# A change to a kernel

A Trainium2 kernel in raw Bass. Each change is traced through the code before it is run; then its result is given, and at the end why.

## The inputs

From the reference program:

~~~python
D_MODEL = 1024
BATCH = 1
SEQ = 1024
DEPTH = 1
DEC_BATCH = 8
DEC_SEQ = 4
PAST_LEN = 1024
PAGE_SIZE = 128
HEAD_DIM = 64
NSA_HEADS = 8
NSA_GROUPS = 2
NSA_HPG = NSA_HEADS // NSA_GROUPS
RET_HEADS = 4
RET_DK = 64
RET_DV = 64
MEM_HEADS = 4
N_MEM = 256
CMP_BLK = 32
CMP_STRIDE = 16
CMP_HID = 256
SLC_BLK = 64
N_SEL = 16
WINDOW = 512
Q_BLK = 128
RET_CHUNK = 128
N_EXPERTS = 32
TOP_K = 4
D_FF = 1024
SWIGLU_LIMIT = 7.0
SWIGLU_ALPHA = 1.702
MOE_BLK = 128
EPS = 1e-6
NEG = -1e30
BIG = 1e9
ROPE_BASE = 10000.0
SLC_RATIO = SLC_BLK // CMP_STRIDE
CMP_OVL = CMP_BLK // CMP_STRIDE - 1
NSA_Q_COLS = NSA_HEADS * HEAD_DIM
NSA_KV_COLS = 2 * NSA_GROUPS * HEAD_DIM
NSA_GATE_COLS = 3 * NSA_HEADS
RET_QK_COLS = RET_HEADS * RET_DK
RET_V_COLS = RET_HEADS * RET_DV
MEM_Q_COLS = MEM_HEADS * HEAD_DIM
SPLIT_SIZES = (NSA_Q_COLS, NSA_KV_COLS, NSA_KV_COLS, NSA_KV_COLS, NSA_GATE_COLS,
               RET_QK_COLS, RET_QK_COLS, RET_V_COLS, RET_V_COLS, MEM_Q_COLS)
~~~

The reference program's inputs, by name, type and shape:

~~~text
x_prompt: float32 [1, 1024, 1024]
x_sample: float32 [8, 4, 1024]
mem_prompt: float32 [1, 256, 1024]
cache_cmp_kv: float32 [1, 80, 128, 2, 2, 64]
cache_slc_kv: float32 [1, 80, 128, 2, 2, 64]
cache_win_kv: float32 [1, 8, 512, 2, 2, 64]
state_ret: float32 [1, 8, 4, 64, 64]
cache_mem_kv: float32 [1, 8, 256, 2, 4, 64]
page_table: int32 [8, 8]
norm1_g: float32 [1, 1024]
w_in: float32 [1, 1024, 2584]
q_norm_g: float32 [1, 64]
k_norm_cmp_g: float32 [1, 64]
k_norm_slc_g: float32 [1, 64]
k_norm_win_g: float32 [1, 64]
cmp_pe_k: float32 [1, 32, 64]
cmp_w1_k: float32 [1, 2048, 256]
cmp_w2_k: float32 [1, 256, 64]
cmp_pe_v: float32 [1, 32, 64]
cmp_w1_v: float32 [1, 2048, 256]
cmp_w2_v: float32 [1, 256, 64]
ret_norm_g: float32 [1, 64]
mem_norm_g: float32 [1, 1024]
w_mem_kv: float32 [1, 1024, 512]
mem_q_norm_g: float32 [1, 64]
mem_k_norm_g: float32 [1, 64]
w_out: float32 [1, 1024, 1024]
norm2_g: float32 [1, 1024]
w_router: float32 [1, 1024, 32]
b_router: float32 [1, 32]
w_up: float32 [1, 32, 1024, 2048]
b_up: float32 [1, 32, 2048]
w_down: float32 [1, 32, 1024, 1024]
b_down: float32 [1, 32, 1024]
~~~

## The kernel

This version passes the check below. Parts that the changes do not touch are left out, as marked.

~~~python
import concourse.bass as bass
from concourse import mybir
from contextlib import ExitStack
ALU = mybir.AluOpType
ACT = mybir.ActivationFunctionType
AX = mybir.AxisListType
F32 = mybir.dt.float32
BF16 = mybir.dt.bfloat16
I32 = mybir.dt.int32
P = 128
D = 1024
KC = D // P
S = 1024
PT = S // P
DB, QS = 8, 4
SR = DB * QS
T = S + SR
NT = PT + 1
HD = 64
G, HPG = 2, 4
NMEM = 256
MT = NMEM // P
IN = 2584
# ... lines 24 to 26 left out
NCMP = 63
HID = 256
PAGES, PAGE = 8, 128
POOL_PAGES = (1, 4, 7)
ACT_PAGES = (2, 5)
WIN = 512
NE, TOPK, FF = 32, 4, 1024
# ... lines 34 to 46 left out
def shape_tables():
# ... lines 48 to 87 left out
    ds = np.zeros((P, 4, SR))
# ... lines 89 to 94 left out
    for half in range(2):
# ... lines 96 to 117 left out
    for names in (early, late + tuple(n for n in tab if n not in early + late)):
        cols, off = [], 0
# ... lines 120 to 133 left out
def rows(t):
    return SR if t == PT else P
def bc(ap, n):
    return ap.unsqueeze(2).broadcast_to([ap.shape[0], ap.shape[1], n])
SRC = [(8, 1), (0, 4), (4, 4)]
SP_PAGES = [pg for pg in range(PAGES) if pg not in POOL_PAGES + ACT_PAGES]
def load_pages(k, eng, gi, sequences, pages, semaphore):
# ... lines 141 to 156 stand in the diff
    for jt in range(4):
        eng.dma_start(rows_of[:, jt].rearrange("p a (r d) -> p r a d", r=2)[:, r], prompt[:, jt, r]).then_inc(semaphore[0], 16)
def phase_project(nc, k):
    i, o, at, C = k.i, k.o, k.at, k.C
    NA = NT + MT
    REST = (IN - 2048) // 4
    SL = [(0, 512), (512, 512), (1024, 512), (1536, 512), (2048, 368), (2416, 168)]
    slices = lambda t: SL if t < NT else [(0, 512)] if t < NA - 1 else [(0, 256), (256, 256)]
    zs = lambda t: 6 * min(t, NT) + max(t - NT, 0) + (t == NA)
    pg = lambda t: 4 * min(t, NT) + max(t - NT, 0)
    with ExitStack() as ctx:
        sb = lambda n, s, d=F32: ctx.enter_context(nc.sbuf_tensor(n, s, d))
        ps = lambda n, s, d=F32: ctx.enter_context(nc.psum_tensor(n, s, d))
        sem = k.sem
# ... lines 171 to 180 left out
        sTm = k.buT[:].rearrange("p (h n) -> p h n", h=4)
# ... lines 182 to 187 left out
        xT = [ps(f"xTp{j}", [P, 4, P]) for j in range(2)]
# ... lines 189 to 195 left out
        s_x = sem("x_loaded")
# ... lines 197 to 204 left out
        s_out = [sem(f"z_stored{j}") for j in range(2)]
        s_dc, s_g0 = sem("project_dve_chain"), sem("gains_ready")
        s_gr, s_gt = sem("gain_rows_loaded"), sem("gain_rows_turned")
# ... lines 208 to 217 left out
        def _(sp):
            def load_x(t):
                if t >= 1:
                    sp.wait_ge(s_xs, t)
                sp.dma_start(xb[:rows(t), :], xsrc(t)).then_inc(s_x, 16)
            wv = i["w_in"][0].rearrange("(c p) n -> p c n", p=P)
            def load_w(n):
                c0, cn = SL[n]
                sp.dma_start(w[:, :, c0:c0 + cn], wv[:, :, c0:c0 + cn]).then_inc(s_w[n], 16)
# ... lines 227 to 231 left out
            with nc.allow_non_contiguous_dma(reason="gain vectors, small"):
                sp.dma_start(gx[:, 1, :], i["mem_norm_g"].rearrange("l (c p) -> p (l c)", p=P)).then_inc(s_c, 16)
                for j, n in enumerate(("q_norm_g", "mem_q_norm_g")):
                    for half in range(2):
                        sp.dma_start(gq[64 * half:64 * half + 64, j:j + 1], i[n].rearrange("l d -> d l")).then_inc(s_c, 16)
            load_w(2)
            sp.dma_start(C[:, P:], i["tables_a"][:, P:]).then_inc(s_c, 16)
            for j, n in enumerate(("k_norm_slc_g", "k_norm_win_g", "mem_k_norm_g")):
                sp.dma_start(ghead[:, j, :], i[n].broadcast_to([P, HD])).then_inc(s_c, 16)
            sp.dma_start(k.tok[:], i["tokens"]).then_inc(s_c, 16)
            sp.dma_start(k.pages[:], i["page_table"].rearrange("(o b) p -> o (b p)", o=1)).then_inc(s_c, 16)
# ... lines 243 to 312 left out
        def _(pe):
            ident = C[:, at["ident"]]
# ... lines 315 to 347 left out
            def project_sample():
# ... lines 349 to 359 left out
                for c in range(KC):
                    for n in range(4):
                        c0 = 2048 + REST * n
# ... lines 363 to 436 left out
        def _(act):
# ... lines 438 to 470 left out
            def evict_sample():
# ... lines 472 to 482 left out
                for n in range(4):
                    c0 = 2048 + REST * n
# ... lines 485 to 537 left out
        def _(dve):
# ... lines 539 to 558 left out
            def norm(t):
# ... lines 560 to 563 left out
                nc.vector.tensor_scalar(hss[:R, 0, :], hss[:R, 0, :], 1.0 / HD, EPS, ALU.mult, ALU.add).then_inc(s_hms, 1)
# ... lines 565 to 585 left out
                if t >= 1:
                    dve.wait_ge(s_pt, pg(t))
# ... lines 588 to 601 left out
            def retention(t):
                dve.wait_ge(s_sT, t + 1)
                nc.vector.tensor_tensor(sTm, sTp[:], C[:, at["dmaskT"]].rearrange("p (h n) -> p h n", h=4), ALU.mult).then_inc(s_sTm, 1)
# ... lines 605 to 616 left out
            dve.wait_ge(s_gt, 1)
# ... lines 618 to 620 left out
            for t in range(NA):
                if t == 1:
                    dve.wait_ge(s_c, 16 * 11)
                    nc.vector.tensor_scalar(gq[:], gq[:], HD ** -0.5, None, ALU.mult).then_inc(s_g0, 1)
# ... lines 625 to 632 left out
                if 1 <= t <= PT:
                    retention(t - 1)
# ... lines 635 to 648 stand in the diff
        w2 = sb("w2", [P, 2, 2, HD])
# ... lines 650 to 663 stand in the diff
        raw, sq, rt = sb("kc_raw", [P, 252]), sb("kc_sq", [P, 252]), sb("kc_rt", [P, 252])
        tp = [ps(f"ctp{j}", [P, 4, P]) for j in range(3)]
        acc = [ps(f"cacc{j}", [P, 512]) for j in range(2)]
        ret_o = [t[:SR, 0, :].rearrange("p (i n) -> p i n", i=2) for t in tp[1:]]
        kcp, vcp, bp = ps("kcp", [P, 512]), ps("vcp", [P, 512]), ps("cbp", [P, 512])
        s_w = [k.s_key_w, sem("value_weights_loaded")]
        s_s, s_x, s_xo = sem("cmp_small_loaded"), k.s_pairs, k.s_pool_pairs
        s_xa = [None] + [sem(f"act_pairs_loaded{j}") for j in range(2)]
        s_t, s_te = sem("pairs_transposed"), [sem("pairs_evicted_dve"), sem("pairs_evicted_act")]
        s_b, s_be = sem("pe_bias_done"), sem("pe_bias_evicted")
        s_m, s_g = sem("hidden_done"), sem("gelu_done")
        s_k, s_v = sem("kc_done"), sem("vc_done")
# ... lines 676 to 680 left out
        s_sg, s_rms, s_rrt, s_st, s_out, s_gt = (sem("silu_sigmoid"), sem("ret_mean_square"), sem("ret_root"), sem("state_updated"),
                                           sem("state_stored"), sem("gates_ready_ret"))
# ... lines 683 to 701 stand in the diff
            sp.dma_start(B[:, 0:first_b], i["tables_b"][:, 0:first_b]).then_inc(s_tb, 16)
            for done, value in k.z_stored:
                sp.wait_ge(done, value)
            sp.dma_start(gain[:], i["ret_norm_g"].broadcast_to([P, HD])).then_inc(s_gn, 16)
            for m in range(2):
                sp.dma_start(st[:, m], dram_state(i["state_ret"])[:, m]).then_inc(s_l, 16)
            load_pages(k, sp, 1, (1, 2, 3), SP_PAGES, s_x)
            sp.dma_start(B[:, first_b:], i["tables_b"][:, first_b:]).then_inc(k.s_tables_b, 16)
            for j, n in enumerate(("k", "v")):
                sp.dma_start(w2[:, j], i[f"cmp_w2_{n}"][0].rearrange("(c p) d -> p c d", p=P)).then_inc(s_s, 16)
# ... lines 712 to 745 stand in the diff
                    act.dma_start(rest_w[:], wv[:, 12:16]).then_inc(s_w[1], 16)
                    for R, ts in ((P, slice(0, PT)), (SR, slice(PT, NT))):
# ... lines 748 to 762 stand in the diff
                    nc.scalar.activation(sq[:, :nn], raw[:, :nn], ACT.Square).then_inc(s_sq, 1)
                    act.wait_ge(s_ms, gi + 1)
                    nc.scalar.activation(rt[:, :nn], rt[:, :nn], ACT.Sqrt).then_inc(s_rt, 1)
                    if gi == 1:
# ... lines 767 to 775 stand in the diff
            def retention():
                pe.wait_ge(s_l, 32)
                pe.wait_ge(s_q, 1)
                pe.wait_ge(s_rm, 1)
                for e in range(2):
                    pe.wait_ge(s_te[e], done_by(3, e))
# ... lines 782 to 788 left out
                for h in range(4):
                    b = 64 * (h % 2)
                    mm = nc.tensor.matmul(ret_d[h // 2][b:b + 64, :], k.kz[:SR, h * 64:h * 64 + 64], vz[:, h].rearrange("p b e -> p (b e)"),
                                          start=True, stop=True)
                mm.then_inc(s_rd, 1)
            for h in range(4):
                b = 64 * (h % 2)
# ... lines 796 to 827 stand in the diff
                            pe.wait_ge(s_be, 1)
                        for jj in range(16):
                            q = 32 * (jj % 4)
# ... lines 831 to 858 stand in the diff
                    if kv == 0:
                        pe.wait_ge(s_st, 1)
                        if gi >= 1:
                            pe.wait_ge(s_kc, gi)
                        for g in range(G):
                            for hh in range(2):
                                mm = nc.tensor.matmul(kcp[64 * g:64 * g + 64, :nb * NCMP].rearrange("p (b n) -> p b n", n=NCMP),
                                                      w2[:, 0, hh, :], h4(hh)[:, g], start=(hh == 0), stop=(hh == 1))
                        mm.then_inc(s_k, 1)
                    else:
# ... lines 869 to 875 left out
                        mm.then_inc(s_v, 1)
# ... lines 877 to 883 left out
        def _(dve):
# ... lines 885 to 890 left out
            def sample_operands():
# ... lines 892 to 897 left out
                for h in range(4):
                    last = nc.vector.tensor_tensor(vz[:, h], k.rvs[:, h * 64:h * 64 + 64].unsqueeze(1).broadcast_to([SR, DB, HD]),
                                                   bc(B[:SR, at["ofrow"]], HD), ALU.mult)
                last.then_inc(s_q, 1)
                dve.wait_ge(s_rs, 1)
                dm = B[:SR, at["dmaskTs"]].rearrange("p (i a n) -> p a i n", a=2, i=2)
# ... lines 904 to 919 stand in the diff
                    last = nc.vector.tensor_copy(k.oret[:SR, PT, :].rearrange("p (i a e) -> p a i e", i=2, a=2)[:, a], ret_o[a][:])
                last.then_inc(s_rc, 1)
                dve.wait_ge(s_rd, 1)
                for m in range(2):
                    f = st[:, m].rearrange("p b e -> p (b e)")
                    last = nc.vector.scalar_tensor_tensor(out=f, in0=f, scalar=C[:, at["decay"]][:, 2 + m:3 + m], in1=ret_d[m][:],
                                                          op0=ALU.mult, op1=ALU.add)
                last.then_inc(s_st, 1)
            def mean_squares():
                for R, ts, a, b in parts:
# ... lines 930 to 932 left out
                    nc.vector.tensor_scalar(ms[:R, a:b], ms[:R, a:b], 1.0 / HD, EPS, ALU.mult, ALU.add).then_inc(s_rms, 1)
            def gates():
                dve.wait_ge(s_sg, 2)
                dve.wait_ge(s_gn, 16)
                for R, ts, a, b in parts:
                    hv = lambda x: x[:R, ts].rearrange("p t (h d) -> p (t h) d", d=64)
                    link(nc.vector.tensor_tensor(k.rg[:R, ts], k.rg[:R, ts], silu[:R, ts], ALU.mult))
                    last = nc.vector.tensor_tensor(hv(k.rg), hv(k.rg), gain[:R].unsqueeze(1).broadcast_to([R, b - a, HD]), ALU.mult)
                last.then_inc(s_gt, 1)
            def normalise():
                dve.wait_ge(s_rrt, 1)
                for R, ts, a, b in parts:
                    hv = lambda x: x[:R, ts].rearrange("p t (h d) -> p (t h) d", d=64)
                    link(nc.vector.reciprocal(ms[:R, a:b], ms[:R, a:b]))
# ... lines 947 to 962 stand in the diff
                    nc.vector.tensor_copy(bias[:, 2 * kv:2 * kv + 2], bp[:, HID * kv:HID * kv + 2]).then_inc(s_be, 1)
# ... lines 964 to 971 stand in the diff
                if op == "S" and kv == 1:
                    dve.wait_ge(s_v, gi + 1)
                    nc.vector.tensor_copy(k.vc[:, b0:b0 + nb, :], vcp[:NCMP, :nb * P].rearrange("p (b x) -> p b x", b=nb)).then_inc(s_vc, 1)
                if op == "N":
# ... lines 976 to 981 left out
def phase_prompt(nc, k):
# ... lines 983 to 985 left out
    UNITS = []
# ... lines 987 to 1018 left out
    with ExitStack() as ctx:
        sb = lambda n, s, d=F32: ctx.enter_context(nc.sbuf_tensor(n, s, d))
        ps = lambda n, s, d=F32: ctx.enter_context(nc.psum_tensor(n, s, d))
        sem = k.sem
# ... lines 1023 to 1035 left out
        s_m, s_sg = sem("masks_ready"), sem("gates_ready")
        s_sc, s_nm, s_ex, s_p = sem("scores_done"), sem("neg_max_ready"), sem("exp_done"), sem("p_scaled")
        s_t, s_te = sem("p_transposed"), sem("pT_evicted")
        s_rt, s_re = sem("ret_transposed"), sem("ret_evicted")
        s_pv, s_o = sem("value_step_done"), sem("attn_out_copied")
        s_dc, s_out, s_z = sem("prompt_dve_chain"), sem("ret_state_stored"), sem("zero_ready")
# ... lines 1042 to 1047 left out
        def _(sp):
            for h in range(4):
                own = slice(64 * (h % 2), 64 * (h % 2) + 64)
                sp.dma_start(o["ret_p"][0, 0, h], k.Rbd[h // 2][own, own]).then_inc(s_out, 16)
            sp.dma_start(k.slot_dram.rearrange("e (r s) w -> (e r) (s w)", r=4), i["empty_slots"].rearrange("e (r s) w -> (e r) (s w)", r=4)).then_inc(s_out, 16)
            sp.wait_ge(s_z, 1)
            for rows_dram in (k.acc_dram, k.h_dram):
                sp.dma_start(rows_dram[T:T + PAD, :].rearrange("(b p) d -> p b d", p=PAD // 2),
                             zero[:PAD // 2].unsqueeze(1).broadcast_to([PAD // 2, 2, D])).then_inc(s_out, 16)
# ... lines 1057 to 1071 left out
        def _(pe):
            ident = C[:, at["ident"]]
            def scores(x):
# ... lines 1075 to 1085 left out
                elif kind == "M":
                    for h in range(4):
                        b = 64 * (h % 2)
                        c0 = 512 * (h % 2) + 256 * (h // 2)
                        mm = nc.tensor.matmul(t[:, c0:c0 + 256], k.mqT[b:b + 64, h // 2, q], k.mkT[b:b + 64, h // 2, :],
                                              start=True, stop=True)
                else:
                    kT, first = (k.ksT, 0) if kind == "L" else (k.kwT, win(qt)[0])
                    n = width(kind, qt)
                    def part(gg, c0, c1, stop=False):
# ... lines 1096 to 1117 left out
            def turn(y):
                x, part = STEPS[y]
# ... lines 1120 to 1130 left out
                else:
                    p = pbuf(qt, c)
                    for n, (j, kt) in enumerate(part):
                        for g in range(G):
                            c0 = base(kind) + j * P
                            mm = nc.tensor.transpose(out[:, (2 * n + g) * P:(2 * n + g + 1) * P], p[:, g, c0:c0 + P], ident)
                mm.then_inc(s_t, 1)
            def values(y):
                x, part = STEPS[y]
# ... lines 1140 to 1185 left out
        def _(act):
            def exponentials(x):
# ... lines 1188 to 1195 left out
                if kind == "M":
                    if qt:
                        act.wait_ge(s_t, last_step[("M", qt - 1, 0)] + 1)
                    for h in range(4):
                        c0 = 512 * (h % 2) + 256 * (h // 2)
# ... lines 1201 to 1216 left out
            def evict(y):
                x, part = STEPS[y]
# ... lines 1219 to 1239 left out
        def _(dve):
# ... lines 1241 to 1300 left out
            def spread_queries():
                dve.wait_ge(s_qz, 1)
                for st in range(2):
                    for g in range(G):
                        h = slice(64 * g, 64 * g + 64)
                        src = k.qT[h, :, S + 16 * st:S + 16 * st + 16].rearrange("p c (b q) -> p b c q", q=QS)
                        dst = k.Qf[h, st, :].rearrange("p (b y c q) -> p b y c q", b=DB // 2, y=2, q=QS)[:, :, g]
# ... lines 1308 to 1316 left out
            nc.vector.tensor_copy(identb[:], C[:, at["ident"]])
# ... lines 1318 to 1343 left out
        for pg in range(PAGES):
# ... lines 1345 to 1359 left out
    c0 = slice(half * 512, half * 512 + 512)
# ... lines 1361 to 1364 left out
def phase_sample(nc, k):
    i, o, at, C, B = k.i, k.o, k.at, k.C, k.B
    NB = DB // 2
    SL, NS, WN, NW, CM = 0, 1024, 1056, 1568, 1600
# ... lines 1369 to 1371 left out
    with ExitStack() as ctx:
        sb = lambda n, s, d=F32: ctx.enter_context(nc.sbuf_tensor(n, s, d))
        ps = lambda n, s, d=F32: ctx.enter_context(nc.psum_tensor(n, s, d))
        sem = k.sem
# ... lines 1376 to 1388 left out
        tp = [ps(f"stp{j}", [P, 4, P]) for j in range(3)]
        ob = ps("sob", [P, 512])
        s_mem, s_w_mix = k.s_mem, sem("w_out_mix_rows_loaded")
        s_t, s_te = sem("cache_transposed"), [sem("cacheT_evicted_dve"), sem("cacheT_evicted_act")]
# ... lines 1393 to 1762 left out
def phase_moe(nc, k):
    i, at, C, B = k.i, k.at, k.C, k.B
    with ExitStack() as ctx:
        sb = lambda n, s, d=F32: ctx.enter_context(nc.sbuf_tensor(n, s, d))
        ps = lambda n, s, d=F32: ctx.enter_context(nc.psum_tensor(n, s, d))
        sem = k.sem
# ... lines 1769 to 1779 left out
        x2 = [natw[:, 2 * D + D * j:2 * D + D * j + D] for j in range(2)]
# ... lines 1781 to 1785 left out
        hot, M = sb("onehot", [P, 2, TOPK, NE]), sb("chosen", [P, NT, NE])
# ... lines 1787 to 1792 left out
        far, firstf, first = sb("first_far_behind", [P, NE]), sb("first_f", [P, 2]), sb("first_expert", [P, 1], I32)
# ... lines 1794 to 1797 left out
        got, turned = sb("slot_rows", [P, 2, 32, 2]), sb("slot_columns", [P, 2, 2, 32])
# ... lines 1799 to 1811 left out
        ones_e, nb, inc, st, over, cap = (row(n) for n in range(6))
# ... lines 1813 to 1816 left out
        tp = [ps(f"etp{j}", [P, 4, P]) for j in range(2)]
# ... lines 1818 to 1821 left out
        s_w, s_g, s_x = k.s_w_out, sem("e_small_loaded"), k.s_x
        s_o, s_x2, s_ss, s_ms, s_rt, s_h = (k.s_projected, sem("x2_ready"), sem("e_squares"), sem("e_mean_square"),
                                            sem("e_root"), sem("h_ready"))
        s_t, s_te, s_ted, s_r, s_l = (sem("x2_transposed"), sem("e_hT_ready"), sem("e_hT_ready_dve"), sem("e_routed"),
                                      sem("logits_ready"))
        s_st = [sem(f"x2_h_stored{j}") for j in range(2)]
        s_ra, s_rb, partial = sem("partial_logits_done"), sem("partial_logits_copied"), k.kz[:, 0:P]
        s_m, s_rk, s_e, s_ge, s_d, s_sc = (sem("chosen_ready"), sem("ranks_done"), sem("gate_diff"), sem("gate_exp_done"),
                                           sem("dest_ready"), sem("slots_scattered"))
# ... lines 1831 to 1834 left out
        s_b, s_bt, s_bc, s_n = sem("bias_loaded"), sem("bias_transposed"), sem("bias_ready"), sem("order_ready")
        s_u = [sem(f"up_piece_loaded{q}") for q in range(2)]
        s_wd = [sem(f"down_piece_loaded{q}") for q in range(2)]
        s_i0, s_hs = sem("first_slots_loaded"), sem("sample_h_stored")
# ... lines 1839 to 1847 left out
        s_out, s_nat, s_fin = [sem(f"summed_loaded{t}") for t in range(NT)], sem("rows_in_order"), sem("outputs_stored")
# ... lines 1849 to 1855 left out
        half = lambda ap, n: ap.rearrange("p (b y x) -> p y b x", b=4, y=2)[:, n]
# ... lines 1857 to 1873 left out
        in_order = lambda ap: ap.rearrange("p (c b j) -> p c b j", b=4, c=KC)
# ... lines 1875 to 1879 left out
        def need(eng, semaphore, value, absorb=False):
# ... lines 1881 to 1885 left out
        def overflow(eng, body, first=None, after=None):
# ... lines 1887 to 2132 left out
                nc.tensor.matmul(rk[:R, 0:NE], B[:, at["before"]][:, :R], M[:, t, :], start=False, stop=True).then_inc(s_rk, 1)
# ... lines 2134 to 2238 left out
        def _(act):
# ... lines 2240 to 2332 left out
            def store_rows(before):
                for m, t in enumerate(ORDER):
                    dst = k.o["xp"][0, t * P:t * P + P, :] if t < PT else k.o["xs"].rearrange("b s d -> (b s) d")
# ... lines 2336 to 2342 left out
        def _(dve):
# ... lines 2344 to 2350 left out
            def rows_out(t, n):
# ... lines 2352 to 2356 left out
                dst = x2[t % 2].rearrange("p (b y c j) -> p y c b j", b=4, y=2, c=4)[:, n]
# ... lines 2358 to 2374 left out
            def choose(t):
                R = rows(t)
                L = k.logits[:R, t % 2, :]
# ... lines 2378 to 2423 left out
            V.tensor_copy(number[:], C[:NE, at["part"]].broadcast_to([NE, P]))
# ... lines 2425 to 2475 left out
            link(V.scalar_tensor_tensor(out=mine[:, 0:1], in0=op[1][0][:NE, NE:NE + 1], scalar=float(NE), in1=C[:NE, at["part"]],
                                        op0=ALU.mult, op1=ALU.subtract))
# ... lines 2478 to 2597 left out
            for n in range(2):
                c0 = slice(512 * n, 512 * n + 512)
# ... lines 2600 to 2602 left out
            def block_body(b):
# ... lines 2604 to 2608 left out
                V.tensor_copy(bu_o[:], k.buT[:, bass.ds(e * 16, 16)]).then_inc(s_bu, 1)
                body(b + NE, OB, bu_o)
                give_y(b + NE, 4)
            def in_stored_order():
                dve.wait_ge(s_yT, 8 * NE)
                V.tensor_copy(stored(last_base), in_order(last_sum)).then_inc(s_pre, 1)
            overflow(dve, block_body, first=in_stored_order, after=lambda nblk: rows_in_order(32))
def program(nc, i, o, at):
    k = Ctx()
    k.i, k.o = i, o
    with ExitStack() as ctx:
        taken = []
        def sem(name):
            taken.append(nc.alloc_semaphore(name))
            return taken[-1]
# ... lines 2624 to 2627 left out
        k.sem = sem
# ... lines 2629 to 2632 left out
        sb = lambda n, s, d=F32: ctx.enter_context(nc.sbuf_tensor(n, s, d))
# ... lines 2634 to 2639 left out
        with ExitStack() as att:
# ... lines 2641 to 2643 left out
            part = lambda off, a, b: shared[:, off:off + a * b].rearrange("p (a b) -> p a b", a=a)
# ... lines 2645 to 2654 left out
            k.pages = sb("pages", [1, DB * PAGES], I32)
# ... lines 2656 to 2660 left out
            nB, nk, nv = i["tables_b"].shape[1], (DB + 1) * NCMP, (DB + 1) * P
            def kept(home):
                k.kept = home[:, 0:nB + nk + nv]
                k.B = home[:, 0:nB]
                k.kcT = home[:, nB:nB + nk].rearrange("p (b n) -> p b n", n=NCMP)
                k.vc = home[:NCMP, nB + nk:nB + nk + nv].rearrange("p (b x) -> p b x", x=P)
            with ExitStack() as early:
                k.w_in = early.enter_context(nc.sbuf_tensor("w_in", [P, KC, IN], F32))
# ... lines 2669 to 2676 stand in the diff
                phase_project(nc, k)
                phase_compress(nc, k)
            sb("kept_part_of_w_in", [P, nB + nk + nv])
            k.mixT = sb("mixT", [P, KC, T])
            recycle()
            with ExitStack() as dec:
                k.nat = dec.enter_context(nc.sbuf_tensor("cache_rows", [P, DB // 2, PAGES, 256], F32))
                k.natw = dec.enter_context(nc.sbuf_tensor("window_rows", [P, DB // 2, 4, 256], F32))
                k.s_cache, k.s_cache_pool = sem("caches_loaded"), sem("pool_caches_loaded")
                k.s_keys, k.s_vals = [sem(f"keys_loaded{b}") for b in range(DB // 2)], sem("values_loaded")
                k.s_keys_pool, k.s_vals_pool = [sem(f"pool_keys_loaded{b}") for b in range(DB // 2)], sem("pool_values_loaded")
# ... lines 2688 to 2695 left out
                k.s_x = [sem(f"xr_loaded{j}") for j in range(2)]
# ... lines 2697 to 2707 left out
_OUTS = [("xp", (1, S, D)), ("xs", (DB, QS, D)), ("cmp_p", (1, 1, S, 2, G, HD)), ("slc_p", (1, 1, S, 2, G, HD)),
         ("win_p", (1, 1, WIN, 2, G, HD)), ("ret_p", (1, 1, 4, HD, HD)), ("mem_p", (1, 1, NMEM, 2, 4, HD)),
         ("cmp_s", (1, DB, QS, 2, G, HD)), ("slc_s", (1, DB, QS, 2, G, HD)), ("win_s", (1, DB, WIN, 2, G, HD)),
         ("ret_s", (1, DB, 4, HD, HD))]
def kernel(**inputs):
    import numpy as _np
    import concourse.bacc as _bacc
    from concourse import mybir as _mybir
    from concourse.bass_utils import run_bass_kernel_spmd as _run
    nc = _bacc.Bacc("TRN2", target_bir_lowering=False, num_devices=1)
# ... lines 2718 to 2723 stand in the diff
    for n, a in given.items():
        arrays[f"in_{n}"] = a
        i[n] = nc.dram_tensor(f"in_{n}", a.shape, _mybir.dt.from_np(a.dtype), kind="ExternalInput").ap()
    for n, shape in _OUTS:
        o[n] = nc.dram_tensor(f"out_{n}", shape, _mybir.dt.float32, kind="ExternalOutput").ap()
# ... lines 2729 to 2731 left out
~~~

## The check

Each version is built for the chip and then run in the instruction-level simulator with its race detector on. The run must end, and the outputs must be finite and agree with the reference within bounds. A version can fail by a data race, a semaphore race, a deadlock, NaN or inf, wrong values, a read of memory that it has not written, or a refusal by the build. The simulator fills memory that was never written with NaN and refuses most reads of bytes that still belong to an earlier tile.

## Change 1, to the kernel above

~~~diff
--- before.py
+++ after.py
@@ -141,16 +141,9 @@
     for b in sequences:
         for pg in pages:
             n = (SRC[gi][0] + b) * PAGES + pg
-            page = eng.value_load(k.pages[0:1, n:n + 1], min_val=0, max_val=k.i["cache_cmp_kv"].shape[1] - 1)
-            h = 64 * (pg % 2)
-            if gi == 1:
-                src = k.i["cache_cmp_kv"][0, bass.ds(page, 1)].rearrange("o (m r) k g d -> (o m) (r k g d)", r=2)
-                eng.dma_start(k.x2_rows[b][h:h + 64, pg // 2], src).then_inc(semaphore[gi], 16)
-                continue
-            src = k.i["cache_cmp_kv"][0, bass.ds(page, 1)].rearrange("o (m r) k g d -> (o m) r (k g) d", r=2)
-            dst = k.x2[b][h:h + 64, pg // 2].rearrange("p a (r d) -> p r a d", r=2)
-            for r in range(2):
-                eng.dma_start(dst[:, r], src[:, r]).then_inc(semaphore[gi], 16)
+            page = eng.value_load(k.pages[0:1, n:n + 1], min_val=0, max_val=k.i["cmp_pages"].shape[0] - 1)
+            src = k.i["cmp_pages"][bass.ds(page, 1)].rearrange("o p x -> (o p) x")
+            eng.dma_start(k.page_home[gi][b][:, pg], src).then_inc(semaphore[gi], 16)
 def load_prompt(k, eng, r, semaphore):
     prompt = k.o["cmp_p"].rearrange("l b (t m r) k g d -> (l b m) t r (k g) d", m=P, r=2)
     rows_of = k.hid.rearrange("p (t a x) -> p t a x", t=4, a=4)
@@ -635,14 +628,17 @@
             norm(NA - 1)
 def phase_compress(nc, k):
     i, o, at, C, B = k.i, k.o, k.at, k.C, k.B
-    SEQ = [("T", 0, 0), ("T", 0, 1), ("M", 0, 0), ("M", 0, 1), ("T", 1, 0), ("S", 0, 0), ("T", 1, 1), ("N", 0, 0),
-           ("S", 0, 1), ("M", 1, 0), ("T", 2, 0), ("S", 1, 0), ("M", 1, 1), ("T", 2, 1), ("N", 1, 0), ("S", 1, 1),
-           ("M", 2, 0), ("S", 2, 0), ("M", 2, 1), ("N", 2, 0), ("S", 2, 1)]
+    SEQ = [("T", 0, 0), ("T", 0, 1), ("M", 0, 0, 0), ("M", 0, 0, 1), ("M", 0, 1, 0), ("M", 0, 1, 1),
+           ("M", 1, 0, 0), ("M", 1, 0, 1), ("S", 0, 0), ("S", 0, 1), ("M", 1, 1, 0), ("N", 0, 0), ("M", 1, 1, 1), ("S", 1, 0),
+           ("M", 2, 0, 0), ("N", 1, 0), ("M", 2, 0, 1), ("S", 1, 1), ("M", 2, 1, 0), ("S", 2, 0), ("M", 2, 1, 1), ("N", 2, 0), ("S", 2, 1)]
     with ExitStack() as ctx:
         sb = lambda n, s, d=F32: ctx.enter_context(nc.sbuf_tensor(n, s, d))
         ps = lambda n, s, d=F32: ctx.enter_context(nc.psum_tensor(n, s, d))
         sem = k.sem
-        xT = [sb(f"x2T{j}", [P, 4, G, 512]) for j in range(2)]
+        second = sb("second_pages", [P, 4, 2048])
+        k.page_home[2] = [second[:, b].rearrange("p (q x) -> p q x", q=PAGES) for b in range(4)]
+        free = second[:].rearrange("p b x -> p (b x)")
+        xT = [free[:, 1024 * j:1024 * j + 1024].rearrange("p (g n) -> p g n", g=G) for j in range(2)]
         rest_w = sb("weight_rest", [P, 4, HID])
         w1 = [[k.key_w[0][:, jj] for jj in range(8)] + [k.key_w[1][:, jj] for jj in range(5)] + [k.buT[:, 0:HID], k.buT[:, HID:2 * HID], k.bdT[:]],
               [k.value_w[jj % 2][:, jj // 2] for jj in range(12)] + [rest_w[:, jj] for jj in range(4)]]
@@ -650,14 +646,14 @@
         pe_c, gkc = k.pe_c, k.gkc
         bias = sb("cbias", [P, 4])
         hid = k.hid[:, 0:2 * 2 * 504].rearrange("p (a b n) -> p a b n", a=2, b=2)
-        x2_of = [[k.hid.rearrange("p (t a x) -> p t a x", t=4, a=4)], k.x2, k.x2]
-        of_v = xT[1][:].rearrange("p b g n -> p (b g n)")
-        of_k = xT[0][:].rearrange("p b g n -> p (b g n)")
-        qx = of_k[:, 1024 + NT * 256:1536 + NT * 256].rearrange("p (i b n) -> p i b n", i=2, b=DB)
-        sTm = of_k[:SR, 1536 + NT * 256:1536 + NT * 256 + 4 * SR].rearrange("p (h n) -> p h n", h=4)
-        vz = of_v[:SR, 1024:3072].rearrange("p (h b d) -> p h b d", h=4, b=DB)
-        st = of_v[:, 3072:4096].rearrange("p (i b d) -> p i b d", i=2, b=DB)
-        silu = xT[0][:].rearrange("p b g n -> p (b g n)")[:, 1024:1024 + NT * 256].rearrange("p (t x) -> p t x", t=NT)
+        pairs = k.hid.rearrange("p (t a x) -> p t a x", t=4, a=4)
+        at_free = lambda off, n: free[:, off:off + n]
+        silu = at_free(2048, NT * 256).rearrange("p (t x) -> p t x", t=NT)
+        qx = at_free(4352, 512).rearrange("p (i b n) -> p i b n", i=2, b=DB)
+        sTm = at_free(4864, 4 * SR)[:SR].rearrange("p (h n) -> p h n", h=4)
+        vz = at_free(4992, 2048)[:SR].rearrange("p (h b d) -> p h b d", h=4, b=DB)
+        st = at_free(7040, 1024).rearrange("p (i b d) -> p i b d", i=2, b=DB)
+        columns = [ap.rearrange("p b (q v g r n) -> p v r b g q n", q=PAGES, v=2, g=G, r=8) for ap in (k.first_pages, second[:])]
         sq_r, ms, gain = sb("ret_sq", [P, 256]), sb("ret_ms", [P, NT * 4]), sb("ret_gain", [P, HD])
         share = sb("one_32nd", [P, 1])
         dram_state = lambda ap: ap[0].rearrange("b (i a) d e -> (a d) i b e", a=2)
@@ -683,19 +679,17 @@
         ret_d = [kcp, vcp]
         ret_s = [t[:SR, 0:2 * SR].rearrange("p (i n) -> p i n", i=2) for t in ret_d]
         s_bp, s_rc, s_tb, s_gn = sem("pe_bias_parts_copied"), sem("s_ret_out_copied"), sem("sample_tables_loaded"), sem("ret_gain_loaded")
-        first_t, first_m, nt_, nm_ = {}, {}, 0, 0
-        for op, gi, kv in SEQ:
-            if op == "T":
-                first_t[gi, kv] = nt_
-                nt_ += SRC[gi][1] * G
-            if op == "M":
-                first_m[gi, kv] = nm_
-                nm_ += 2
+        s_h1, s_hc, s_hs = sem("first_half_done"), sem("first_half_copied"), sem("halves_summed")
+        pass_of = {x[1:]: n for n, x in enumerate(x for x in SEQ if x[0] == "M")}
+        halves = [acc, tp[1:]]
         by_phase = lambda ap: ap.rearrange("p (r n) -> p n r", r=8)
         in_order = lambda t: t[:].rearrange("p a b -> p (a b)").rearrange("p (n r) -> p n r", r=8)
-        nT = lambda gi: SRC[gi][1] * G
         done_by = lambda n, e: (n + 1 - e) // 2
         block = ctx.enter_context(nc.Block())
+        def second_home_free(eng):
+            eng.wait_ge(s_m, 4)
+            eng.wait_ge(s_gt, 1)
+            eng.wait_ge(s_out, 32)
         @block.sync
         def _(sp):
             first_b = at["dmaskTs"].stop
@@ -712,34 +706,24 @@
             sp.wait_ge(s_st, 1)
             for m in range(2):
                 sp.dma_start(dram_state(o["ret_s"])[:, m], st[:, m]).then_inc(s_out, 16)
-            sp.wait_ge(s_t, first_t[1, 1] + nT(1))
+            second_home_free(sp)
             load_pages(k, sp, 2, range(4), SP_PAGES, s_x)
-            sp.wait_ge(s_out, 32)
         @block.gpsimd
         def _(pool):
             nc.gpsimd.memset(qx[:], 0.0).then_inc(s_z, 1)
             load_pages(k, pool, 1, (1, 2, 3), POOL_PAGES, s_xo)
-            pool.wait_ge(s_t, first_t[1, 1] + nT(1))
+            second_home_free(pool)
             load_pages(k, pool, 2, range(4), POOL_PAGES, s_xo)
         @block.scalar
         def _(act):
             wv = i["cmp_w1_v"][0].rearrange("(c p) h -> p c h", p=P)
             for e in range(2):
                 act.dma_start(k.value_w[e], wv[:, e:12:2]).then_inc(s_w[1], 16)
-            for op, gi, kv in SEQ:
+            for op, gi, kv, *half in SEQ:
                 nb = SRC[gi][1]
                 if op == "T":
-                    for m in range(nT(gi)):
-                        n = first_t[gi, kv] + m
-                        if n % 2 == 1:
-                            act.wait_ge(s_t, n + 1)
-                            if gi == 1 and kv == 0:
-                                act.wait_ge(s_gt, 1)
-                            if gi == 1 and kv == 1:
-                                act.wait_ge(s_out, 32)
-                            if gi >= 1:
-                                act.wait_ge(s_m, first_m[gi - 1, kv] + 2)
-                            nc.scalar.copy(by_phase(xT[kv][:, m // G, m % G, :]), in_order(tp[n % 3])).then_inc(s_te[1], 1)
+                    act.wait_ge(s_t, 2 * kv + 2)
+                    nc.scalar.copy(by_phase(xT[kv][:, 1, :]), in_order(tp[(2 * kv + 1) % 3])).then_inc(s_te[1], 1)
                 if (op, gi, kv) == ("T", 0, 1):
                     for done, value in k.z_stored:
                         act.wait_ge(done, value)
@@ -748,15 +732,20 @@
                         nc.scalar.activation(silu[:R, ts], k.rg[:R, ts], ACT.Sigmoid).then_inc(s_sg, 1)
                     load_pages(k, act, 1, range(4), ACT_PAGES, s_xa)
                 if op == "M":
+                    hh = half[0]
+                    n = pass_of[gi, kv, hh]
+                    out = hid[:, kv, hh, :nb * 126]
                     if gi == 0:
                         act.wait_ge(s_be, kv + 1)
-                    if gi >= 1:
-                        act.wait_ge((s_k, s_v)[kv], gi)
-                    for hh in range(2):
-                        n = first_m[gi, kv] + hh
                         act.wait_ge(s_m, n + 1)
-                        nc.scalar.activation(hid[:, kv, hh, :nb * 126], acc[n % 2][:, :nb * 126], ACT.Gelu_apprx_tanh,
-                                             bias=bias[:, 2 * kv + hh:2 * kv + hh + 1]).then_inc(s_g, 1)
+                        src = acc[n % 2][:, :nb * 126]
+                    else:
+                        act.wait_ge(s_hs, n - 3)
+                        src = out
+                    nc.scalar.activation(out, src, ACT.Gelu_apprx_tanh, bias=bias[:, 2 * kv + hh:2 * kv + hh + 1]).then_inc(s_g, 1)
+                    if (gi, kv, hh) == (0, 1, 1):
+                        second_home_free(act)
+                        load_pages(k, act, 2, range(4), ACT_PAGES, s_xa)
                 if op == "N":
                     nn = nb * NCMP
                     act.wait_ge(s_raw, gi + 1)
@@ -767,9 +756,6 @@
                         act.wait_ge(s_rms, 2)
                         nc.scalar.activation(ms[:, 0:4 * PT], ms[:, 0:4 * PT], ACT.Sqrt)
                         nc.scalar.activation(ms[:SR, 4 * PT:], ms[:SR, 4 * PT:], ACT.Sqrt).then_inc(s_rrt, 1)
-                if (op, gi, kv) == ("N", 0, 0):
-                    act.wait_ge(s_t, first_t[1, 1] + nT(1))
-                    load_pages(k, act, 2, range(4), ACT_PAGES, s_xa)
         @block.tensor
         def _(pe):
             ident = C[:, at["ident"]]
@@ -796,32 +782,23 @@
                 mm = nc.tensor.matmul(ret_s[h % 2][:, h // 2, :], k.rT[b:b + 64, 4 + h // 2, :SR], k.rT[b:b + 64, h // 2, :SR],
                                       start=True, stop=True)
             mm.then_inc(s_rs, 1)
-            for op, gi, kv in SEQ:
+            for op, gi, kv, *half in SEQ:
                 b0, nb = SRC[gi]
                 if op == "T":
-                    if (gi, kv) == (1, 0):
-                        pe.wait_ge(s_rc, 1)
                     if kv == 0:
-                        pe.wait_ge(s_x[gi], 16 * (gi * nb * len(SP_PAGES) if gi else 4))
-                        pe.wait_ge(s_xo[gi], 16 * (gi * nb * len(POOL_PAGES) if gi else 4))
-                        if gi:
-                            pe.wait_ge(s_xa[gi], 16 * gi * nb * len(ACT_PAGES))
-                    for m in range(nT(gi)):
-                        n = first_t[gi, kv] + m
+                        pe.wait_ge(s_x[0], 64)
+                        pe.wait_ge(s_xo[0], 64)
+                    for g in range(G):
+                        n = 2 * kv + g
                         if n >= 3:
                             for e in range(2):
                                 pe.wait_ge(s_te[e], done_by(n - 2, e))
                         for jt in range(4):
-                            if gi != 1:
-                                mm = nc.tensor.transpose(tp[n % 3][:, jt, :], x2_of[gi][m // G][:, jt, kv * G + m % G, :], ident)
-                                continue
-                            for r in range(2):
-                                c0 = 256 * r + 64 * (kv * G + m % G)
-                                mm = nc.tensor.matmul(tp[n % 3][64 * r:64 * r + 64, jt, :], k.x2_rows[m // G][:, jt, c0:c0 + 64], ident,
-                                                      start=True, stop=True)
+                            mm = nc.tensor.transpose(tp[n % 3][:, jt, :], pairs[:, jt, kv * G + g, :], ident)
                         mm.then_inc(s_t, 1)
-                if op == "M":
-                    if gi == 0:
+                if op == "M" and gi == 0:
+                    hh = half[0]
+                    if hh == 0:
                         pe.wait_ge(s_w[kv], 16 * (4 - kv))
                         pe.wait_ge(k.s_enc, 64)
                         if kv:
@@ -831,28 +808,49 @@
                             mm = nc.tensor.matmul(bp[q:q + 32, HID * kv:HID * kv + HID], pe_c[:, kv, jj:jj + 1].broadcast_to([P, 32]),
                                                   w1[kv][jj], start=jj < 4, stop=jj >= 12)
                         mm.then_inc(s_b, 1)
-                    n_t = first_t[gi, kv] + nT(gi)
-                    for e in range(2):
-                        pe.wait_ge(s_te[e], done_by(n_t, e))
-                    for hh in range(2):
-                        n = first_m[gi, kv] + hh
-                        if n >= 2:
-                            pe.wait_ge(s_g, n - 1)
-                        for jj in range(16):
-                            rhs = xT[kv][:, :nb].rearrange("p b g m -> p (b g) m")[:, :, 64 * (jj % 8) + jj // 8:64 * (jj % 8) + jj // 8 + NCMP]
-                            mm = nc.tensor.matmul(acc[n % 2][:, :nb * 126].rearrange("p (b n) -> p b n", n=NCMP),
-                                                  w1[kv][jj][:, hh * P:hh * P + P], rhs, start=(jj == 0), stop=(jj == 15))
-                        mm.then_inc(s_m, 1)
-                        if gi == 0 and hh == 0:
-                            pe.wait_ge(s_bp, kv + 1)
-                            for part in range(2):
-                                mm = nc.tensor.matmul(bp[:, HID * kv + part:HID * kv + part + 1], sq_r[:, part * P:part * P + P], share[:],
-                                                      start=True, stop=True)
-                            mm.then_inc(s_b, 1)
-                    if gi == 0 and kv == 1:
+                        for e in range(2):
+                            pe.wait_ge(s_te[e], done_by(2 * kv + 2, e))
+                    n = pass_of[gi, kv, hh]
+                    if n >= 2:
+                        pe.wait_ge(s_g, n - 1)
+                    for jj in range(16):
+                        c0 = 64 * (jj % 8) + jj // 8
+                        mm = nc.tensor.matmul(acc[n % 2][:, :126].rearrange("p (g n) -> p g n", n=NCMP),
+                                              w1[kv][jj][:, hh * P:hh * P + P], xT[kv][:, :, c0:c0 + NCMP], start=(jj == 0), stop=(jj == 15))
+                    mm.then_inc(s_m, 1)
+                    if hh == 0:
+                        pe.wait_ge(s_bp, kv + 1)
+                        for part in range(2):
+                            mm = nc.tensor.matmul(bp[:, HID * kv + part:HID * kv + part + 1], sq_r[:, part * P:part * P + P], share[:],
+                                                  start=True, stop=True)
+                        mm.then_inc(s_b, 1)
+                    if kv == 1 and hh == 1:
                         retention()
+                if op == "M" and gi:
+                    hh = half[0]
+                    n = pass_of[gi, kv, hh]
+                    if kv == 0 and hh == 0:
+                        pe.wait_ge(s_x[gi], 16 * nb * len(SP_PAGES))
+                        pe.wait_ge(s_xo[gi], 16 * nb * len(POOL_PAGES))
+                        pe.wait_ge(s_xa[gi], 16 * nb * len(ACT_PAGES))
+                    if n == 4:
+                        pe.wait_ge(s_g, 4)
+                    elif n == 5:
+                        pe.wait_ge(s_rc, 1)
+                    else:
+                        pe.wait_ge(s_hs, n - 5)
+                    for jj in range(16):
+                        out = halves[n % 2][jj // 8]
+                        out = out[:].rearrange("p a b -> p (a b)") if n % 2 else out[:]
+                        out = out.rearrange("p (b g q n) -> p g b q n", b=nb, g=G, q=PAGES)
+                        for g in range(G):
+                            mm = nc.tensor.matmul(out[:, g], w1[kv][jj][:, hh * P:hh * P + P], columns[gi - 1][:, kv, jj % 8, :, g],
+                                                  start=jj % 8 == 0 and g == 0, stop=jj % 8 == 7 and g == G - 1)
+                        if jj == 7:
+                            mm.then_inc(s_h1, 1)
+                    mm.then_inc(s_m, 1)
                 if op == "S":
-                    pe.wait_ge(s_g, first_m[gi, kv] + 2)
+                    pe.wait_ge(s_g, pass_of[gi, kv, 1] + 1)
                     if gi == 0 and kv == 0:
                         pe.wait_ge(s_s, 16 * 2)
                     h4 = lambda hh: hid[:, kv, hh, :nb * 126].rearrange("p (b g n) -> p g b n", g=G, n=NCMP)
@@ -904,16 +902,19 @@
                 so = sTm[:].rearrange("p (i a) n -> p a i n", a=2)
                 nc.vector.tensor_tensor(so[:, 0], ret_s[0][:], dm[:, 0], ALU.mult)
                 nc.vector.tensor_tensor(so[:, 1], ret_s[1][:], dm[:, 1], ALU.mult).then_inc(s_rm, 1)
-            def turned(gi, kv):
-                for m in range(nT(gi)):
-                    n = first_t[gi, kv] + m
-                    if n % 2 == 0:
-                        dve.wait_ge(s_t, n + 1)
-                        if gi == 1 and kv == 1:
-                            dve.wait_ge(s_out, 32)
-                        if gi >= 1:
-                            dve.wait_ge(s_m, first_m[gi - 1, kv] + 2)
-                        nc.vector.tensor_copy(by_phase(xT[kv][:, m // G, m % G, :]), in_order(tp[n % 3])).then_inc(s_te[0], 1)
+            def turned(kv):
+                dve.wait_ge(s_t, 2 * kv + 1)
+                nc.vector.tensor_copy(by_phase(xT[kv][:, 0, :]), in_order(tp[(2 * kv) % 3])).then_inc(s_te[0], 1)
+            def sum_of_halves(gi, kv, hh):
+                n = pass_of[gi, kv, hh]
+                first, next_ = ((t[:].rearrange("p a b -> p (a b)") if n % 2 else t[:]).rearrange("p (x n) -> p x n", n=64) for t in halves[n % 2])
+                out = hid[:, kv, hh, :].rearrange("p (x n) -> p x n", n=NCMP)
+                dve.wait_ge((s_k, s_v)[kv], gi)
+                dve.wait_ge(s_h1, n - 3)
+                nc.vector.tensor_copy(out, first[:, :, 0:NCMP]).then_inc(s_hc, 1)
+                dve.wait_ge(s_m, n + 1)
+                dve.wait_ge(s_hc, n - 3)
+                nc.vector.tensor_tensor(out, next_[:, :, 1:64], out, ALU.add).then_inc(s_hs, 1)
             def sample_state():
                 dve.wait_ge(s_ro, 1)
                 for a in range(2):
@@ -947,16 +948,18 @@
                     link(nc.vector.tensor_tensor(hv(k.oret), hv(k.oret), bc(ms[:R, a:b], HD), ALU.mult))
                     link(nc.vector.tensor_tensor(k.oret[:R, ts], k.oret[:R, ts], k.rg[:R, ts], ALU.mult))
             nc.vector.memset(share[:], 1.0 / 32)
-            for op, gi, kv in SEQ:
+            for op, gi, kv, *half in SEQ:
                 b0, nb = SRC[gi]
                 nn = nb * NCMP
                 if (op, gi, kv) == ("S", 0, 1):
                     mean_squares()
-                if (op, gi, kv) == ("M", 2, 0):
+                if (op, gi, kv, half) == ("M", 2, 0, [0]):
                     normalise()
                 if op == "T":
-                    turned(gi, kv)
-                if op == "M" and gi == 0:
+                    turned(kv)
+                if op == "M" and gi:
+                    sum_of_halves(gi, kv, half[0])
+                if op == "M" and gi == 0 and half[0] == 0:
                     dve.wait_ge(s_b, 2 * kv + 1)
                     nc.vector.tensor_copy(sq_r[:], bp[:, HID * kv:HID * kv + HID]).then_inc(s_bp, 1)
                     dve.wait_ge(s_b, 2 * kv + 2)
@@ -964,8 +967,8 @@
                     if kv == 0:
                         sample_operands()
                         gates()
-                    else:
-                        sample_state()
+                if (op, gi, kv, half) == ("M", 0, 1, [1]):
+                    sample_state()
                 if op == "S" and kv == 0:
                     dve.wait_ge(s_k, gi + 1)
                     nc.vector.tensor_copy(raw[:, :nn], kcp[:, :nn]).then_inc(s_raw, 1)
@@ -2669,8 +2672,8 @@
                 strip = lambda c: k.w_in[:, c, 512:2560]
                 by_row = lambda ap: ap.rearrange("p (c h) -> p c h", h=HID)
                 k.hid = strip(2)
-                k.x2 = [strip(3 + b).rearrange("p (t a x) -> p t a x", t=4, a=4) for b in range(4)]
-                k.x2_rows = [strip(3 + b).rearrange("p (t x) -> p t x", t=4) for b in range(4)]
+                k.first_pages = k.w_in[:, 3:7, 512:2560]
+                k.page_home = [None, [strip(3 + b).rearrange("p (q x) -> p q x", q=PAGES) for b in range(4)], None]
                 k.key_w = [by_row(strip(7)), by_row(k.w_in[:, 1, 1280:2560])]
                 k.value_w = [k.w_in[:, 2:8, 256 * e:256 * e + 256] for e in range(2)]
                 kept(k.w_in[:].rearrange("p c n -> p (c n)"))
@@ -2718,6 +2721,8 @@
     (tables_a, tables_b), at, tokens, slots = shape_tables()
     arrays, i, o = {}, {}, {}
     given = {n: _np.ascontiguousarray(inputs[n]) for n in _INS}
+    rows = given.pop("cache_cmp_kv")[0].reshape(-1, 8, 8, 2, 2, G, HD)
+    given["cmp_pages"] = _np.ascontiguousarray(rows.transpose(0, 3, 6, 4, 5, 2, 1)).reshape(-1, P, 256)
     given["tables_a"], given["tables_b"] = tables_a, tables_b
     given["tokens"] = tokens
     given["empty_slots"] = slots
~~~

### Trace

1. The hunks, in order.
   - `load_pages`: one DMA of [128, 256] per page from `cmp_pages` into `k.page_home[gi][b][:, pg]`.
   - `SEQ`: new order. M steps are split by half, and T steps exist only for gi 0.
   - `second` [P,4,2048] replaces the two `xT` tiles. `silu`, `qx`, `sTm`, `vz`, `st` are recut from it, and `columns` views are added.
   - Semaphores `s_h1`, `s_hc`, `s_hs`, with `pass_of`, `halves` and `second_home_free`.
   - SP and Pool: both wait through `second_home_free` before the second pages.
   - ACT: `T` evicts one tile, gelu waits `s_hs` for gi >= 1, and the loads move to M(0,1,1).
   - PE: gi 0 keeps the transposes; gi >= 1 multiplies page columns into two banks per pass.
   - DVE: `turned(kv)`, `sum_of_halves`, and the guards on `normalise` and `sample_state`.
   - `program` defines `first_pages` and `page_home`; `kernel` adds the host transpose.

2. Is the host layout right? `reshape(-1, 8, 8, 2, 2, G, HD)` gives page, n, r, parity, k, g, d, with token 16n+2r+parity. `transpose(0, 3, 6, 4, 5, 2, 1)` gives partition 64*parity+d and free order (v g r n) of 256. `columns` splits `(q v g r n)` the same way. Window n needs phase r of group n for jj < 8 and of group n+1 for jj >= 8. `first[:, :, 0:NCMP]` plus `next_[:, :, 1:64]` supplies that, so the values agree.

3. Does the space hold? The old `xT` pair was 2*4096*4 = 32768 bytes per partition, and `second` is 8192*4 = 32768. Cuts: xT 0–2048, silu 2048–4352, qx to 4864, sTm to 4992, vz to 7040, st to 8064, under 8192. There is no overlap.

4. Page counts: gi 1 and gi 2 each add 16 per page. SP has 3 pages and 4 sequences, so `s_x[gi]` reaches 192, which PE asks for as `16 * nb * len(SP_PAGES)`. Pool reaches 192 and ACT 128, and both match. Sequence 0 of gi 1 is not loaded by SP or Pool here (`(1, 2, 3)`); its call is in lines left out, and it still adds 16 per page as before.

5. Could second pages overwrite live data? `second_home_free` waits `s_m` 4 (xT read by all four gi 0 passes), `s_gt` 1 (silu read), and `s_out` 32 (st stored). The store follows `s_st`, which follows `s_rd`, PE's last retention matmul. The Trainium skill's TensorE page says matmuls start and complete in program order, so the earlier reads of `qx`, `sTm` and `vz` are done by then. Ordered.

6. PSUM for the new passes. Pass 4 uses `acc`, freed by `s_g` 4. Pass 5 uses `tp[1:]`, after `s_te` 2 on both engines and `s_rc` 1. Pass 6 waits `s_hs` 1 and pass 7 waits `s_hs` 2. With nb 4, each output is 4*2*8*8 = 512 fp32, exactly one bank. `start` is set only at jj%8 == 0 and g == 0; g 1 lands on columns whose bits that start cleared, so it overwrites. The PSUM page describes this idiom for disjoint columns, so nothing is lost.

7. Does the wait on `s_k` at the first sum stall? DVE at M(1,0,0) waits `s_k` 1, from S(0,0). PE runs passes 4 and 5 without any `s_hs` wait, then S(0,0), which needs `s_g` 2 and `s_st` 1. DVE issues `sample_state` at M(0,1,1), earlier in its own order. Progress holds: `s_k` becomes 1 and both sums run. M(1,1,0) waits `s_v` 1; PE puts S(0,1) before pass 6, so that clears too.

8. Now the middle of `SEQ`: M(1,1,1), S(1,0), M(2,0,0), N(1,0,0). Passes number 0–3 for gi 0, 4–7 for gi 1, and M(2,0,0) is pass 8. After gi 1 DVE has incremented `s_hs` four times.

9. DVE at M(2,0,0): the guard `(op, gi, kv, half) == ("M", 2, 0, [0])` is true, as `*half` yields the list `[0]`. So `normalise()` is issued first, and it begins `dve.wait_ge(s_rrt, 1)`. Only after it does the loop reach `sum_of_halves(2, 0, 0)`.

10. Who increments `s_rrt`? The only printed increment is on ACT, inside `if op == "N":` under `if gi == 1:`, in `nc.scalar.activation(ms[:SR, 4 * PT:], ...).then_inc(s_rrt, 1)`. That is ACT's N(1,0,0).

11. What precedes it on ACT? M(2,0,0), where gi >= 1 takes `act.wait_ge(s_hs, n - 3)`, that is `s_hs` >= 5. Only `sum_of_halves` increments `s_hs`; the count stands at 4, and the fifth comes from the DVE call queued behind `normalise`. DVE therefore waits for ACT's N(1,0,0), and ACT waits for DVE's sum of pass 8.

12. Could another schedule break the cycle? Each engine issues in its own program order, and the waits sit in those streams. In the old `SEQ`, `("N", 1, 0)` stood before `("M", 2, 0)`, so ACT raised `s_rrt` before DVE asked for it; the new list puts `("M", 2, 0, 0)` ahead of `("N", 1, 0)` while the guard stayed at M(2,0,0). PE does not help: pass 8 waits `s_hs` 3, already met, and pass 9 waits 4, also met, but PE never signals `s_rrt` or `s_hs`.

13. Remaining places. The sum reads one PSUM operand and one SBUF operand, which is legal for VectorE. `s_hc` orders its copy before its add. `max_val` uses `cmp_pages.shape[0] - 1`, the page count less one. ACT's loads at M(0,1,1) wait on `s_out` 32, which depends on DVE, PE and SP work already queued ahead, so there is no earlier stall.

14. Weighing: layout, space, page counts and bank reuse close. The cycle between `s_rrt` and `s_hs` at M(2,0,0) is certain on every schedule. No earlier fault appears in the printed lines, so the forecast is a deadlock with DVE held in `normalise` and ACT held before the pass 8 gelu.

Verdict before the run: it deadlocks (chance of passing: 3 in 100).

### Result

The version deadlocked.

~~~text
DeadlockException: Deadlock detected!
simulate(): machine quiescent with 58 timeline(s) still parked — deadlock:
  core 0 I-2984: parked on SemWait { wait: SyncWait { sync_type: semaphore, id: 191, ant_name: Some("halves_summed"), wait_mode: sem_ge_imm, wait_value: Some(5), wait_reg: None }, receive_overhead_ns: 8 }
  core 0 I-3380: parked on SemWait { wait: SyncWait { sync_type: semaphore, id: 165, ant_name: Some("kc_squared"), wait_mode: sem_ge_imm, wait_value: Some(2), wait_reg: None }, receive_overhead_ns: 29 }
[cut]
~~~

## Trying a fix

Steps 9 to 11 found it: I-2984's `halves_summed` >= 5 is ACT's pass 8 wait; I-3380's `kc_squared` >= 2 is likely PE's N(1,0,0). The message is cut. `normalise()` must follow N(1,0,0) on DVE; the guard alone moves, keeping the new `SEQ`.

~~~diff
--- before.py
+++ after.py
@@ -954,5 +954,5 @@
                 if (op, gi, kv) == ("S", 0, 1):
                     mean_squares()
-                if (op, gi, kv, half) == ("M", 2, 0, [0]):
+                if (op, gi, kv, half) == ("M", 2, 0, [1]):
                     normalise()
                 if op == "T":
~~~

DVE now issues the pass 8 sum first, raising `s_hs` to 5. ACT can finish that gelu and N(1,0,0), which raises `s_rrt` before DVE needs it at M(2,0,1). PE's own wait at pass 9 is only `s_hs` 4. No buffer or count changes. The left-out N steps, their PSUM use, and a race in the second page loads that the deadlock hid remain the risk; the printed waits appear complete, so a pass is likely. Chance of passing: 85 in 100.

The patched version passed the check.

The pass confirms that the cycle is gone and that no fault hidden behind it stops the run; the patched version was not run on a chip. The patch cures the fault. It gives up only the earlier place of `normalise()` in DVE's stream and keeps the whole of the change. Moving `("N", 1, 0)` ahead of `("M", 2, 0, 0)` in `SEQ` is another place to mend, untested. That `kc_squared` is PE's wait is a guess at left-out lines. The printed lines show only that `normalise()` must follow the pass 8 sum on DVE; that it must also follow DVE's N(1,0,0), as the try says, rests on who raises `s_ms`, in lines left out.

## Why change 1 failed

Each engine's waits sit in one in-order stream, so an increment must not need work that stands behind the wait for it. This rule comes from the code. Before the change, `("N", 1, 0)` preceded `("M", 2, 0)`, which protected the same `normalise` body. The Trainium skill's page on debugging hangs lists unsatisfiable semaphore waits as a cause of hangs, so a chip would hang too (not run).

The trace in hindsight. The forecast of a deadlock was right, by the right cause. Steps 9 to 11 decided it, and they hold. The value 5 in the message is the one that step 11 derived; the standing count of four is not printed.

Step 4 rested on a left-out call for sequence 0 of group 1. The pass of the patched version settles that its counts are met in the simulator, and likewise that the layout, space and bank reuse of steps 2, 3 and 6 pass there. The trace did not foresee the `kc_squared` wait, whose lines are left out; it likely follows from the same cycle.

To carry over. When a shared schedule list is reordered or its entries split, recheck every action pinned to one entry: on each engine, the increment it waits for must not stand behind work that the waiting engine issues only after that action.
